# Two-layer modulated trunk with feed-forward, causal attention and gated linear recurrence

A Trainium2 kernel in Tile, and a series of changes to it. Each change is traced through the code, then its result is given.

The kernel records every load, matmul, activation and vector step of two layers as an `Op` in a `Program`, with dependencies taken from the reads and writes of `Buf` objects. `schedule` gives each operation a modelled start time and each buffer without a fixed address a place in a ring, a phase arena or one of eight PSUM banks, and the operations are then issued in that order. Weights and activations are split into a rounded high part and a low remainder, so that most products are three matmuls accumulated in one bank. Each sublayer ends in `down`, which accumulates the output projection over `k` in PSUM and lets VectorE add the gated result into the residual tiles `x[d]`. The sum of squares for the next RMS scale is taken beside it, and hooks work out the modulation vectors that are still to come.

## The inputs

The reference program's inputs, by name, type and shape:

~~~text
x: float32 [1, 256, 1024]
c: float32 [1, 1024]
mod_w: float32 [2, 1024, 9216]
mod_b: float32 [2, 9216]
norm_g: float32 [2, 3, 1024]
ffn_w_gu: float32 [2, 2, 1024, 5632]
ffn_w_down: float32 [2, 2, 2816, 1024]
sb_w_qkv: float32 [1, 1024, 3072]
sb_w_o: float32 [1, 1024, 1024]
lru_w_in: float32 [1, 1024, 2560]
lru_conv_w: float32 [1, 4, 1280]
lru_conv_b: float32 [1, 1280]
lru_w_r: float32 [1, 10, 128, 128]
lru_b_r: float32 [1, 1280]
lru_w_i: float32 [1, 10, 128, 128]
lru_b_i: float32 [1, 1280]
lru_lambda: float32 [1, 1280]
lru_w_out: float32 [1, 1280, 1024]
final_norm_g: float32 [1024]
~~~

## The kernel

This version passes the check below. Parts that the changes do not touch are left out, as marked.

~~~python
from contextlib import ExitStack
import concourse.bass as bass
import concourse.tile as tile
from concourse import mybir
from concourse._compat import with_exitstack
F32 = mybir.dt.float32
F32R = mybir.dt.float32r
BF16 = mybir.dt.bfloat16
AF = mybir.ActivationFunctionType
ALU = mybir.AluOpType
PSUM = bass.MemoryType.PSUM
P = 128
T = 256
TX = T + 2
D = 1024
KD = D // P
DFF = 2816
NF = DFF // P
DR = 1280
NR = DR // P
NB = NR // 2
S = 384
EPS = 1e-6
NEG = -1e30
LRU_C = 8.0
MAC = 0.5
CH = 2048
HALF = 1024
SQ = 8
NFIRST = 2
LAT0 = 950.0
SMALL = (0, 7)
OFF_NG = 0
OFF_MB = OFF_NG + 6 * KD
OFF_FG = OFF_MB + 2 * 9 * KD
OFF_CW = OFF_FG + KD
OFF_CB = OFF_CW + 4 * NR
OFF_BR = OFF_CB + NR
OFF_BI = OFF_BR + NR
OFF_LAM = OFF_BI + NR
NPAR = OFF_LAM + NR
NP0 = OFF_MB + 3 * KD
TABLES = {
# ... lines 44 to 50 left out
TABLE_NS = 1283.0
CELL = P
LOOK, MARGIN = 6, 500.0
class Space:
    def __init__(self, name, cells, view, prev=()):
        self.name, self.cells, self.view, self.prev = name, cells, view, prev
        self.queue, self.head, self.live = [], 0, 0
        self.exclusive = False
        self.last = 0.0
        self.free = [0.0] * cells
    def fit(self, n):
        best = None
        for a in range(self.cells - n + 1):
            part = self.free[a : a + n]
            if None in part:
                continue
            t = max(part)
            if best is None or t < best[0]:
                best = (t, a)
        return best
    def drained(self):
        return self.head == len(self.queue) and self.live == 0
class Buf:
    def __init__(self, space=None, n=1, ap=None, name=""):
        self.space, self.n, self.fixed, self.name = space, n, ap, name
        self.at, self.uses, self.hist, self.all, self.users = None, 0, {}, [], []
    def __call__(self):
        return self.fixed if self.fixed is not None else self.space.view(self.at, self.n)
class Op:
    __slots__ = ("eng", "cost", "fn", "deps", "succ", "left", "ready", "allocs", "bufs", "table", "prio", "nominal",
                 "start", "end", "seq", "soft", "lat")
LAT = {"PE": 230.0, "ACT": 210.0, "DVE": 170.0, "DMA": 2000.0, "POOL": 200.0}
START = {"PE": 1170.0, "DVE": 2840.0, "ACT": 1960.0, "DMA": 1750.0}
SAME = {"PE": 0.0, "ACT": 140.0, "DVE": 60.0, "DMA": 0.0, "POOL": 100.0}
class Program:
    def __init__(self):
        self.ops, self.loads = [], {}
        self.pe = 0.0
    def op(self, eng, cost, fn, r=(), w=(), after=(), table=None, lat=None):
        o = Op()
        o.eng, o.cost, o.fn, o.table, o.lat = eng, cost, fn, table, lat
        o.deps, o.succ, o.allocs, o.seq = {}, [], [], len(self.ops)
        o.nominal = self.pe if eng == "PE" else None
        if eng == "PE":
            self.pe += cost
            self.last_pe = o
        bufs = set()
        for acc, write in ((r, False), (w, True)):
            for b in acc:
                b, part = b if isinstance(b, tuple) else (b, None)
                bufs.add(b)
                if write and b.space is not None and not b.hist:
                    o.allocs.append(b)
                    b.space.queue.append(b)
                parts = list(b.hist) if part is None else [part, None]
                for q in parts:
                    h = b.hist.get(q)
                    if h is None:
                        continue
                    if h[0] is not None:
                        o.deps[h[0]] = True
                    if write:
                        for x in h[1]:
                            o.deps.setdefault(x, False)
                if write:
                    if part is None:
                        b.hist = {None: [o, []]}
                    else:
                        b.hist[part] = [o, []]
                else:
                    b.hist.setdefault(part, [None, []])[1].append(o)
        for x in after:
            o.deps.setdefault(x, False)
        o.deps.pop(o, None)
        for b in bufs:
            b.uses += 1
            b.users.append(o)
            if b.space is not None and b.space.exclusive:
                for x in b.all:
                    if x.eng != eng:
                        o.deps[x] = True
                b.all.append(o)
        o.bufs = bufs
        self.ops.append(o)
        return o
    @staticmethod
    def lag(a, b, data):
        if a.eng == b.eng:
            return SAME[a.eng] if data else 0.0
        return (a.lat or LAT[a.eng]) if data else 100.0
    def schedule(self):
# ... lines 142 to 233 left out
        while len(order) < len(ops):
# ... lines 235 to 272 left out
            if o.eng == "ACT":
                if t - busy >= TABLE_NS and (gap is None or t - busy > gap[0]):
                    gap = (t - busy, o)
                if o.table is not None:
# ... lines 277 to 284 left out
            free[o.eng] = o.end
            if o.eng == "PE":
                late = t - o.nominal
            for b in o.allocs:
                sp = b.space
                sp.head += 1
                sp.live += 1
                b.at = sp.fit(b.n)[1]
                for i in range(b.at, b.at + b.n):
                    sp.free[i] = None
            for b in o.bufs:
                b.uses -= 1
                if b.uses == 0 and b.space is not None:
                    sp = b.space
                    sp.live -= 1
                    t = o.end + 120.0 if b.hist else o.end
                    b.rel = max(getattr(b, "rel", 0.0), t)
                    for i in range(b.at, b.at + b.n):
                        sp.free[i] = b.rel
                    sp.last = max(sp.last, b.rel)
                else:
                    b.rel = max(getattr(b, "rel", 0.0), o.end + 120.0)
            for s, data in o.succ:
                s.left -= 1
                s.ready = max(s.ready, o.end + self.lag(o, s, data))
                if not s.left:
                    cand[s.eng].append(s)
            order.append(o)
        return sorted(order, key=lambda o: o.start)
def c_act(n, psum=False, ptr=0):
    return (51.0 if psum else 93.0) + 0.8333 * n + 93.0 * ptr
def c_dve(n):
    return 68.0 + 1.042 * n
def c_mm(n, passes=3):
    return passes * (max(n, 256) / 2.4 + 2.5)
def c_dma(n):
    return n * P * 4 / 360.0 + 20.0
@with_exitstack
def trunk(ctx, tc, xT, cb, par, modw, gu0, gu, wdn, qk, wv, wo, win, wri, wout, out):
    nc = tc.nc
    act, dve, pe, pool, sp = nc.scalar, nc.vector, nc.tensor, nc.gpsimd, nc.sync
    ctx.enter_context(tc.manual_schedule())
    pr = Program()
    const = ctx.enter_context(tc.tile_pool(name="const", bufs=1))
    psum = ctx.enter_context(tc.tile_pool(name="ps", bufs=1, space=PSUM))
    def f32(ap):
        return ap.bitcast(F32)
    def ring(name, n, cols, dt=F32, pl=const):
        tiles = [pl.tile([P, cols], dt, tag=f"{name}{i}", name=f"{name}{i}") for i in range(n)]
        return Space(name, n, lambda at, _: tiles[at]), tiles
    banks, _ = ring("bank", 8, 512, pl=psum)
    banks.exclusive = True
    rawr, _ = ring("raw", 3, CH)
    modr, _ = ring("rawm", 3, D)
    whr, _ = ring("wh", 7, HALF, F32R)
    wlr, _ = ring("wl", 7, HALF, F32R)
    hxr, _ = ring("hx", 20, TX, F32R)
    sqr, _ = ring("sq", 2, T)
    ssqr, _ = ring("ssq", 2, T)
    rmsr, _ = ring("rms", 1, T)
    rstr, _ = ring("rst", 1, T)
    hpr, _ = ring("hpre", 3, T)
    bcr, _ = ring("bc", 4, 2)
    tr, _ = ring("tr", 2, T)
    sgr, _ = ring("sg", 3, T)
    ar, at = ring("a", 3, T)
    xbr, xbt = ring("xb", 2, T + 4)
    phase = {"tiles": None, "stack": None, "now": -1}
    phases = []
    def new_phase(r_cells, f_cells):
        k = len(phases)
        prev = phases[-1]["spaces"] if phases else ()
        ph = {"size": (r_cells, f_cells)}
        def view(which):
            def v(at, n):
                enter(k)
                return phase["tiles"][which][:, at * CELL : (at + n) * CELL]
            return v
        ph["spaces"] = tuple(
            Space(f"ph{k}{n}", c, view(i), prev) for i, (n, c) in enumerate((("r", r_cells), ("f", f_cells))))
        phases.append(ph)
        return ph["spaces"]
    def enter(k):
        if phase["now"] == k:
            return
        assert phase["now"] == k - 1
        if phase["stack"] is not None:
            phase["stack"].close()
        st = ExitStack()
        pl = st.enter_context(tc.tile_pool(name=f"ph{k}", bufs=1, reuse_waits="tile"))
        tiles = []
        for n, c, dt in zip("rf", phases[k]["size"], (F32R, F32)):
            tiles.append(pl.tile([P, c * CELL], dt, name=f"arena{n}{k}") if c else None)
        phase.update(tiles=tiles, stack=st, now=k)
    def fixed(name, cols, dt=F32):
        return const.tile([P, cols], dt, tag=name, name=name)
# ... lines 381 to 410 left out
    def col(off, n=1):
        return pars()[:, off : off + n]
    def dma(dst, src, n, w, after=(), lat=None):
        return pr.op("DMA", c_dma(n), lambda: sp.dma_start(dst(), src), w=w, after=after, lat=lat)
    def A(o, i, f, n, r, w, table=None, psum=False, ptr=0, after=(), **kw):
        def fn():
            act.activation(o(), i(), f, **{k: (v() if callable(v) else v) for k, v in kw.items()})
        return pr.op("ACT", c_act(n, psum, ptr), fn, r, w, after, table)
    def V(fn, n, r, w, cost=None, ptr=0):
        return pr.op("DVE", cost or c_dve(n) + 62.0 * ptr, fn, r, w)
    def load(src, n, name, chain=None, size=HALF):
# ... lines 422 to 426 left out
        for a in range(0, n, size):
# ... lines 428 to 432 left out
            def fh(h=h, a=a, m=m):
                act.activation(h()[:, :m], raw()[:, a : a + m], AF.Copy)
            def fl(h=h, lo=lo, a=a, m=m):
                dve.tensor_tensor(lo()[:, :m], raw()[:, a : a + m], f32(h()[:, :m]), ALU.subtract)
            pr.op("ACT", c_act(m), fh, [(raw, part)], [h])
# ... lines 438 to 440 left out
    class Acc:
        def __init__(self, name):
            self.b = Buf(banks, name=name)
            self.started = False
        def group(self, part, o, w, wc, xs, xc, stop, parts=(None,), passes=(0, 1, 2)):
            b = self.b
            start = not self.started
            self.started = True
            wh, wl = w
            xh, xl = xs
            def fn():
                seq = ((wh, xh), (wh, xl), (wl, xh))
                for n, i in enumerate(passes):
                    u, v = seq[i]
                    pe.matmul(o(b()), wc(u()), xc(v()), start=start and n == 0, stop=stop and n == len(passes) - 1,
                              skip_group_check=True)
            n = xs_n[0]
            rd = [wh, wl] + [(t, q) for t in (xh, xl) for q in parts]
            if not start:
                rd.append((b, "start"))
            wr = [(b, part)] + ([(b, "start")] if start else [])
            return pr.op("PE", c_mm(n, len(passes)), fn, rd, wr)
    xs_n = [T]
    def group32(acc, part, o, w, wc, x32, xc, n, stop):
        b = acc.b
        start = not acc.started
        acc.started = True
        pr.op("PE", c_mm(n, 4), lambda: pe.matmul(o(b()), wc(w()), xc(x32()), start=start, stop=stop, skip_group_check=True),
              [w, x32] + ([] if start else [(b, "start")]), [(b, part)] + ([(b, "start")] if start else []))
    def group(acc, part, o, w, wc, xs, xc, n, stop, parts=(None,)):
        xs_n[0] = n
        return acc.group(part, o, w, wc, xs, xc, stop, parts)
    mraw, mfin = {}, {}
    def mod_tile(l, s, w, t, after=(), lat=None):
        key = (l, s, w)
        if key not in mraw:
            mraw[key] = Buf(ap=fixed(f"mr{l}{s}{w}", KD))
            mfin[key] = Buf(ap=fixed(f"mf{l}{s}{w}", KD))
        m = mraw[key]
        raw = Buf(modr)
        load_ = dma(raw, modw[l, (s * 3 + w) * KD + t], D, [raw], after, lat)
        def fn():
            dve.scalar_tensor_tensor(raw(), raw(), 1.0, cact(), ALU.mult, ALU.mult, accum_out=m()[:, t : t + 1])
        V(fn, D, [raw, cact], [raw, (m, t)])
        return load_
    def mod_final(l, s, w, t0=0, n=KD):
        m, f = mraw[l, s, w], mfin[l, s, w]
        b = OFF_MB + (l * 9 + s * 3 + w) * KD + t0
        rr = [(m, t) for t in range(t0, t0 + n)]
        ww = [(f, t) for t in range(t0, t0 + n)]
        pp = [(pars, 0)] if l == s == 0 else [pars]
        mi = lambda: m()[:, t0 : t0 + n]
        fo = lambda: f()[:, t0 : t0 + n]
        if w == 0:
            V(lambda: dve.tensor_tensor(fo(), mi(), col(b, n), ALU.add), n, rr + pp, ww)
            return
        V(lambda: dve.tensor_tensor(mi(), mi(), col(b, n), ALU.add), n, rr + pp, rr)
        if w == 1:
            g = OFF_NG + (l * 3 + s) * KD + t0
            V(lambda: dve.scalar_tensor_tensor(fo(), mi(), 1.0, col(g, n), ALU.add, ALU.mult), n, rr + pp, ww)
        else:
            wt = MAC if s != 1 else 1.0
            V(lambda: dve.tensor_scalar(fo(), mi(), 1.0, wt, ALU.add, ALU.mult), n, rr, ww)
    ssq, hcur, gcur = {}, {}, {}
    def add_square(gen, d):
        if d == 0:
            q = ssq[gen] = Buf(ssqr)
            A(q, x[d], AF.Square, T, [x[d]], [q])
            return
        q = Buf(sqr)
        A(q, x[d], AF.Square, T, [x[d]], [q])
        a = ssq[gen]
        if gen == "end" and d >= KD - 2:
            ssq[gen] = (a if isinstance(a, tuple) else (a,)) + (q,)
        else:
            V(lambda: dve.tensor_tensor(a(), a(), q(), ALU.add), T, [q, a], [a])
    def rstd(gen):
        qs = ssq.pop(gen)
        qs = qs if isinstance(qs, tuple) else (qs,)
        b = Buf(banks)
        for i, q in enumerate(qs):
            pr.op("PE", c_mm(T, 4), lambda i=i, q=q: pe.matmul(b()[:, :T], ones, q(), start=i == 0, stop=i == len(qs) - 1),
                  [q] + [b] * (i > 0), [b])
        r = Buf(rmsr)
        o = Buf(rstr)
        A(r, lambda: b()[:, :T], AF.Ln, T, [b], [r], table="lnexp", psum=True, ptr=1, bias=eps_t, scale=1.0 / D)
        A(o, r, AF.Exp, T, [r], [o], table="lnexp", scale=-0.5)
        return o
    def scaled(gen, d):
        gs, sh = mfin[gen + (1,)], mfin[gen + (0,)]
        hi, lo = Buf(hxr), Buf(hxr)
        gcur.setdefault(gen, []).append((hi, lo))
        c = slice(d, d + 1)
        shc = lambda: sh()[:, c].to_broadcast([P, 2])
        A(lambda: hi()[:, T:], shc, AF.Copy, 2, [(sh, d)], [(hi, 1)])
        V(lambda: dve.tensor_tensor(lo()[:, T:], shc(), f32(hi()[:, T:]), ALU.subtract), 2, [(sh, d), (hi, 1)], [(lo, 1)])
        A(lambda: hi()[:, :T], x[d], AF.Copy, T, [x[d], (gs, d)], [(hi, 0)], ptr=1, scale=lambda: gs()[:, c])
        V(lambda: dve.scalar_tensor_tensor(lo()[:, :T], x[d](), gs()[:, c], f32(hi()[:, :T]), ALU.mult, ALU.subtract), T,
          [x[d], (gs, d), (hi, 0)], [(lo, 0)], ptr=1)
    def norm_chunk(gen, d, q):
        gs, sh = mfin[gen + (1,)], mfin[gen + (0,)]
        hp, hi, lo = Buf(hpr), Buf(hxr), Buf(hxr)
        hcur.setdefault(gen, []).append((hi, lo))
        c = slice(d, d + 1)
        V(lambda: dve.scalar_tensor_tensor(hp(), x[d](), gs()[:, c], q(), ALU.mult, ALU.mult), T, [x[d], (gs, d), q], [hp], ptr=1)
        A(lambda: hi()[:, :T], hp, AF.Identity, T, [hp, (sh, d)], [hi], ptr=1, bias=lambda: sh()[:, c])
        V(lambda: dve.scalar_tensor_tensor(lo()[:, :T], hp(), sh()[:, c], f32(hi()[:, :T]), ALU.add, ALU.subtract), T,
          [hp, (sh, d), hi], [lo], ptr=1)
    def norm(gen, q):
        for d in range(KD):
            norm_chunk(gen, d, q)
    def down(l, s, nxt, srcs, ys, nlast, hook=None, post=None, n32=0):
        accs = [Acc(f"acc_{l}_{s}_{i}") for i in range(5)]
        place = [(accs[d // 2], d % 2) for d in range(7)] + [(accs[4], 0)]
        gate = mfin[l, s, 2]
        n = len(srcs)
        ws = []
        def step(d, k):
            acc, j = place[d]
            y, yc = ys(k)
            o = lambda b: b[:, j * T : (j + 1) * T]
            if k < 2 * n32:
                c0 = (k % 2) * D + d * P
                group32(acc, j, o, ws[k], lambda u: u[:, c0 : c0 + P], y, lambda v: v[:, yc], T, False)
            else:
                group(acc, j, o, ws[k], lambda u: u[:, d * P : (d + 1) * P], y, lambda v: v[:, yc], T, k == 2 * n - 1)
        def residual(d):
            acc, j = place[d]
            def fn():
                dve.scalar_tensor_tensor(x[d](), acc.b()[:, j * T : (j + 1) * T], gate()[:, d : d + 1], x[d](), ALU.mult,
                                         ALU.add)
            V(fn, T, [(acc.b, j), (gate, d), x[d]], [x[d]], ptr=1)
            add_square(nxt, d)
            if nxt != "end":
                scaled(nxt, d)
            else:
                A(x[d], x[d], AF.Copy, T, [x[d], pars], [x[d]], ptr=1, scale=lambda: col(OFF_FG + d))
        for c in range(n):
            if c < n32:
                raw = Buf(rawr)
                dma(raw, srcs[c], CH, [raw])
                ws += [raw, raw]
            else:
                ws += load(srcs[c], CH, f"dn_{l}_{s}_{c}")
            if hook is not None:
                hook(c)
            if c < n - nlast:
                for d in range(KD):
                    for k in (2 * c, 2 * c + 1):
                        step(d, k)
            if post is not None:
                post(c)
        for ds in ((0, 1), (2, 3), (4, 5), (6,), (7,)):
# ... lines 594 to 596 left out
            for d in ds:
                residual(d)
    def up(acc, ws, hx_):
        for k in range(KD):
            for g in range(2):
                c0 = (k % 4) * 256 + g * P
                group(acc, (g, 0), lambda b, g=g: b[:, g * T : (g + 1) * T], ws[k // 4],
                      lambda u, c0=c0: u[:, c0 : c0 + P], hx_[k], lambda v: v[:, :T], T, k == KD - 1)
    def up_first(gen, ws, scale=(1.0, 1.0)):
        gx = gcur.pop(gen)
        accs = {}
        for i, w in enumerate(ws):
            if i == 1:
                q = rstd(gen)
            accs[i] = [Acc(f"first_{gen}_{i}_{g}") for g in range(2)]
            for k in range(KD):
                for g in range(2):
                    c0 = (k % 4) * 256 + g * P
                    group(accs[i][g], 0, lambda b: b[:, :TX], w[k // 4], lambda u, c0=c0: u[:, c0 : c0 + P], gx[k],
                          lambda v: v, TX, k == KD - 1, parts=(0, 1))
        def evict(i, g):
            b, t, c = accs[i][g].b, Buf(tr), Buf(bcr)
            V(lambda: dve.tensor_scalar(c()[:, :1], b()[:, T : T + 1], scale[g], None, ALU.mult), 1, [b], [c])
            V(lambda: dve.scalar_tensor_tensor(t(), b()[:, :T], scale[g], q(), ALU.mult, ALU.mult), T, [b, q], [t])
            return t, c, lambda: c()[:, :1]
# ... lines 622 to 624 left out
    def swiglu_tile(acc, y):
        b = acc.b
        sg, a = Buf(sgr), Buf(ar)
        A(sg, lambda: b()[:, :T], AF.Silu, T, [(b, (0, 0))], [sg], table="silu", psum=True)
        V(lambda: dve.tensor_tensor(a(), b()[:, T:], sg(), ALU.mult), T, [(b, (1, 0)), sg], [a])
        split(y, a, T)
    def split(y, a, n):
        A(y[0], a, AF.Copy, n, [a], [y[0]])
        V(lambda: dve.tensor_tensor(y[1](), a(), f32(y[0]()), ALU.subtract), n, [a, y[0]], [y[1]])
    def ffn(l, s, nxt, hook):
        j = 2 * l + (s == 2)
        R, F = new_phase(2 * NF * 2, 0)
        ys = []
        def tile_out():
            ys.append((Buf(R, 2), Buf(R, 2)))
            return ys[-1]
# ... lines 641 to 644 left out
            def early(k, w):
                if k < KD:
                    last[:] = [mod_tile(0, 0, w, k, last, LAT0)]
                    if k == 0 and w == 0:
                        chained(lambda: pars()[:, :NP0], par[:, :NP0], NP0, [(pars, 0)])
                        mod_final(0, 0, 1, k, 1)
                    if k or w == 0:
                        mod_final(0, 0, w, k, 1)
# ... lines 653 to 659 left out
                def chain(dst, src, n, w):
                    chained(dst, src, n, w)
                    done[0] += n
                    if done[0] % HALF == 0:
                        early(k + 1, 2 - done[0] // HALF)
# ... lines 665 to 674 left out
            def first_out(g, gr, gc, u, ur, uc):
                sg, a = Buf(sgr), Buf(ar)
                A(sg, g, AF.Silu, T, [g, gr], [sg], table="silu", ptr=1, bias=gc)
                V(lambda: dve.scalar_tensor_tensor(a(), u(), uc(), sg(), ALU.add, ALU.mult), T, [u, ur, sg], [a], ptr=1)
                split(tile_out(), a, T)
# ... lines 680 to 688 left out
    def attention(l, s, nxt, hook):
        R, F = new_phase(88, 24)
# ... lines 691 to 698 left out
        def v_load(fp):
            vs[fp] = (Acc(f"v{fp}"), load(wv[fp], CH, f"v{fp}"))
        def v_mm(fp, tb):
            acc, w = vs[fp]
            for k in range(KD):
# ... lines 704 to 708 left out
                acc.started = True
                def fn(start=start, k=k, hh=hh, hl=hl, wh=wh, wl=wl, c0=c0, b=b):
                    o = b()[:, tb * T : (tb + 1) * T]
                    for n, (u, v) in enumerate(((hh, wh), (hh, wl), (hl, wh))):
                        pe.matmul(o, u()[:, tb * P : (tb + 1) * P], v()[:, c0 : c0 + 256], start=start and n == 0,
                                  stop=k == KD - 1 and n == 2, skip_group_check=True)
                pr.op("PE", c_mm(T), fn, [wh, wl, hh, hl] + ([] if start else [(b, "start")]),
                      [(b, tb)] + ([(b, "start")] if start else []))
        def v_out(fp):
            acc, _ = vs[fp]
            b = acc.b
            y = Buf(R, 4, name=f"vh{fp}"), Buf(R, 4, name=f"vl{fp}")
            rd = [(b, 0), (b, 1)]
            A(y[0], b, AF.Copy, 512, rd, [y[0]], psum=True)
            V(lambda: dve.tensor_tensor(y[1](), b(), f32(y[0]()), ALU.subtract), 512, rd + [y[0]], [y[1]])
            vs[fp] = y
        def q_load(f):
            return load(qk[f], CH, f"qk{f}")
        def q_proj(f):
            if f == 0:
                firsts.append(up_first((l, s), [q_load(i) for i in range(NFIRST)], (0.125, 1.0)))
            y = qs[f] = Buf(R, 4, name=f"qh{f}"), Buf(R, 4, name=f"ql{f}")
            if f < NFIRST:
                def put(g, t, rd, c):
                    cols = slice(g * T, (g + 1) * T)
                    A(lambda: y[0]()[:, cols], t, AF.Identity, T, [t, rd], [(y[0], g)], ptr=1, bias=c)
                    V(lambda: dve.scalar_tensor_tensor(y[1]()[:, cols], t(), c(), f32(y[0]()[:, cols]), ALU.add,
                                                       ALU.subtract), T, [t, rd, (y[0], g)], [(y[1], g)])
                for g, v in enumerate(next(firsts[0])):
                    put(g, *v)
                return
            acc = Acc(f"qk{f}")
            up(acc, q_load(f), hcur[l, s])
            def put2(g, scale):
                b, rd = acc.b, (acc.b, (g, 0))
                cols = slice(g * T, (g + 1) * T)
                A(lambda: y[0]()[:, cols], lambda: b()[:, cols], AF.Copy, T, [rd], [(y[0], g)], psum=True, scale=scale)
                V(lambda: dve.scalar_tensor_tensor(y[1]()[:, cols], b()[:, cols], scale, f32(y[0]()[:, cols]), ALU.mult,
                                                   ALU.subtract), T, [rd, (y[0], g)], [(y[1], g)])
            for g in range(2):
                put2(g, (0.125, 1.0)[g])
        W2 = 2 * S
        BL = (slice(0, T), slice(T, S))
        def blk(ap, i):
            return ap.rearrange("p (e s) -> p e s", e=2)[:, :, BL[i]]
        def hd(ap, e):
            return ap[:, e * S : (e + 1) * S]
        def scores(f):
            qh, ql = qs.pop(f)
            zs[f] = Buf(banks), Buf(banks)
            u = Buf(F, 6, name=f"u{f}")
            def head(e):
                b = zs[f][e]
                rows = slice(e * 64, (e + 1) * 64)
                def fn():
                    for i, (kc, qc) in enumerate(((slice(T, T + P), slice(0, T)), (slice(T + P, 2 * T), slice(P, T)))):
                        for n, (u, v) in enumerate(((qh, qh), (qh, ql), (ql, qh))):
                            pe.matmul(b()[:, BL[i]], u()[rows, kc], v()[rows, qc], start=n == 0 and i == 0, stop=False,
                                      skip_group_check=True)
                    diag = b().rearrange("p (e t) -> p e t", e=2)[:, :, :P]
                    pe.matmul(diag, ident, mask.rearrange("p (e t) -> p e t", e=2), start=False, stop=True,
                              skip_group_check=True)
                pr.op("PE", 2 * c_mm(T) + c_mm(T, 1), fn, [qh, ql], [b])
                A(lambda: hd(u(), e), lambda: b()[:, :S], AF.Abs, S, [b], [(u, e)], psum=True)
            for e in range(2):
                head(e)
            A(u, u, AF.Exp, W2, [u], [u], table="lnexp", scale=-1.0)
            A(u, u, AF.Ln, W2, [u], [u], table="lnexp", bias=1.0)
            for e in range(2):
                V(lambda e=e, b=zs[f][e]: dve.scalar_tensor_tensor(hd(u(), e), b()[:, :S], 0.0, hd(u(), e), ALU.max, ALU.add),
                  S, [zs[f][e], (u, e)], [(u, e)])
            y = ws_[f] = Buf(R, 6, name=f"sh{f}"), Buf(R, 6, name=f"sl{f}")
            split(y, u, W2)
        def sums(f):
            sp_ = ws_.pop(f)
            w = Buf(F, 6, name=f"w{f}")
            def head(e):
                b = zs[f][e]
                def fn():
                    for q in sp_:
                        pe.matmul(b()[:, :S], ntri, hd(q(), e), start=False, stop=False, skip_group_check=True)
                    for j, q in enumerate(sp_):
                        pe.matmul(b()[:, P:T], none_, hd(q(), e)[:, T:], start=False, stop=j == 1, skip_group_check=True)
                pr.op("PE", c_mm(S, 2) + c_mm(P, 2), fn, list(sp_), [b])
                A(lambda: hd(w(), e), lambda: b()[:, :S], AF.Exp, S, [b], [(w, e)], table="lnexp", psum=True)
            for e in range(2):
                head(e)
            zs.pop(f)
            y = os_[f] = Buf(R, 6, name=f"wh{f}"), Buf(R, 6, name=f"wl{f}")
            split(y, w, W2)
        def values(f):
            wh, wl = os_.pop(f)
            vh, vl = vs[f // 2]
            b = Buf(banks)
            def fn():
                for tb in range(2):
                    vc = slice(tb * T + (f % 2) * P, tb * T + (f % 2 + 1) * P)
                    o = b() if tb == 0 else b().rearrange("p (e t) -> p e t", e=2)[:, :, P:]
                    for i, (u, v) in enumerate(((vh, wh), (vh, wl), (vl, wh))):
                        pe.matmul(o, u()[:, vc], blk(v(), tb), start=tb == 0 and i == 0, stop=i == 2,
                                  skip_group_check=True)
            pr.op("PE", c_mm(512) + c_mm(T), fn, [vh, vl, wh, wl], [b])
            oh, ol = os_[f] = Buf(R, 2, name=f"oh{f}"), Buf(R, 2, name=f"ol{f}")
            for e in range(2):
                rows = slice(e * 64, (e + 1) * 64)
                bi = lambda e=e, rows=rows: b()[rows, e * T : (e + 1) * T]
                A(lambda rows=rows: oh()[rows, :], bi, AF.Copy, T, [b], [(oh, e)], psum=True)
                V(lambda rows=rows, bi=bi: dve.tensor_tensor(ol()[rows, :], bi(), f32(oh()[rows, :]), ALU.subtract), T,
                  [b, (oh, e)], [(ol, e)])
        def v_proj(fp):
            v_load(fp)
            for tb in range(2):
                v_mm(fp, tb)
            v_out(fp)
# ... lines 823 to 832 left out
        def tail(c):
            if c == 0:
                values(6)
                sums(7)
            if c == 1:
                values(7)
        down(l, s, nxt, [wo[:, 2 * c : 2 * c + 2, :].rearrange("p k d -> p (k d)") for c in range(4)],
             lambda k: (os_[k], slice(0, T)), 2, lambda c: hook(8 + c), tail)
    def rglru(l, s, nxt):
        N32 = 1
        R, F = new_phase(8 * (NB - N32), 86)
        xc, rr, th, gt, sig, wg, firsts = {}, {}, {}, {}, [], {}, []
        def of(t, n):
            return t[n // 2], n % 2, slice((n % 2) * T, (n % 2 + 1) * T)
        def conv(n, evict):
            xb = Buf(xbr)
            evict(n % 2, xb)
            if n % 2 == 0:
                xc[n // 2] = Buf(F, 4)
            c, e, cs = of(xc, n)
            V(lambda: dve.tensor_scalar(c()[:, cs], xb()[:, 1 : 1 + T], col(OFF_CW + n), col(OFF_CB + n), ALU.mult,
                                        ALU.add), T, [xb, pars], [(c, e)], ptr=2)
            for tap in range(1, 4):
                V(lambda tap=tap: dve.scalar_tensor_tensor(c()[:, cs], xb()[:, 1 + tap : 1 + tap + T],
                                                           col(OFF_CW + tap * NR + n), c()[:, cs], ALU.mult, ALU.add), T,
                  [xb, pars, (c, e)], [(c, e)], ptr=1)
# ... lines 859 to 889 left out
                def evict(e, xb):
                    t, rd, c = ts[e]
                    A(lambda: xb()[:, 4:], t, AF.Identity, T, [t, rd], [xb], ptr=1, bias=c)
# ... lines 893 to 895 left out
                def evict(e, xb):
                    A(lambda: xb()[:, 4:], lambda: acc.b()[:, e * T : (e + 1) * T], AF.Copy, T, [(acc.b, (e, 0))], [xb],
                      psum=True)
            for e in range(2):
                conv(2 * n2 + e, evict)
        def gate_proj(n2):
            acc = Acc(f"gt{n2}")
            up(acc, load(win[0, n2], CH, f"gt{n2}"), hcur[l, s])
            b = acc.b
            g = gt[n2] = Buf(F, 4)
            A(g, b, AF.Copy, 2 * T, [(b, (0, 0)), (b, (1, 0))], [g], psum=True)
# ... lines 907 to 915 left out
        def decay(n2):
            r, t, q = rr[n2], th[n2], Buf(F, 4)
            for e in range(2):
                n, cs = 2 * n2 + e, slice(e * T, (e + 1) * T)
                exps.append(A(lambda cs=cs: r()[:, cs], lambda cs=cs: r()[:, cs], AF.Exp, T, [(r, e), nsp], [(r, e)],
                              table="exp", ptr=1, scale=lambda n=n: nsp()[:, n : n + 1], after=sig))
            A(q, r, AF.Square, 2 * T, [(r, 0), (r, 1)], [q])
            tt = [(t, 0), (t, 1)]
            V(lambda: dve.scalar_tensor_tensor(t(), q(), 1.0, t(), ALU.add, ALU.mult), 2 * T, [q] + tt, tt)
        def scan(n2):
            r, t, c = rr[n2], th[n2], xc[n2]
            tt, cc = [(t, 0), (t, 1)], [(c, 0), (c, 1)]
            sqs.append(A(t, t, AF.Sqrt, 2 * T, tt, tt, table="sqrt", after=exps))
            V(lambda: dve.tensor_tensor(c(), c(), t(), ALU.mult), 2 * T, cc + tt, cc)
            for e in range(2):
                cs = slice(e * T, (e + 1) * T)
                V(lambda cs=cs: dve.tensor_tensor_scan(t()[:, cs], r()[:, cs], c()[:, cs], 0.0, ALU.mult, ALU.add), T,
                  [(c, e), (r, e)], [(t, e)])
# ... lines 934 to 956 left out
    def final():
        q = rstd("end")
        def put(d0, n):
            o = xall[:, d0 * T : (d0 + n) * T].rearrange("p (d t) -> p d t", d=n)
            V(lambda: dve.tensor_tensor(o, o, q().unsqueeze(1).to_broadcast([P, n, T]), ALU.mult), n * T,
              x[d0 : d0 + n] + [q], x[d0 : d0 + n])
            pr.op("DMA", c_dma(n * T), lambda: sp.dma_start(out[:, d0 : d0 + n, :], o), x[d0 : d0 + n], [])
        for d0, n in ((0, 1), (1, 1), (2, 2), (4, 2), (6, 1), (7, 1)):
            put(d0, n)
    last = []
    def chained(dst, src, n, w):
        last[:] = [dma(dst, src, n, w, last, LAT0)]
    def first_loads():
        c, b = Buf(modr), [Buf(banks), Buf(banks)]
        total = Buf(ssqr)
        def square(d):
# ... lines 973 to 976 left out
            else:
                A(q, x[d + 1], AF.Square, T, [x[d + 1]], [q])
            def add(a, b):
                V(lambda: dve.tensor_tensor(a(), a(), b(), ALU.add), T, [a, b], [a])
            if d == KD - 2:
# ... lines 982 to 987 left out
        for d in range(0, KD, 2):
            o = xall[:, d * T : (d + 2) * T].rearrange("p (d t) -> p d t", d=2)
            chained(lambda o=o: o, xT[:, d : d + 2, :], 2 * T, x[d : d + 2])
            if d == 0:
                last[:] = [pr.op("DMA", 450.0, lambda: sp.dma_start(c()[:1, :], cb), [], [c], last, lat=LAT0 - 440.0)]
                for h in range(2):
                    cs = slice(h * 512, (h + 1) * 512)
                    pr.op("PE", 4 * 427.0, lambda h=h, cs=cs: pe.matmul(b[h]()[:, :], ones[:1, :], c()[:1, cs], start=True,
                                                                        stop=True), [c], [b[h]])
                    A(lambda cs=cs: cact()[:, cs], b[h], AF.Silu, 512, [b[h]], [(cact, h)], table="silu", psum=True)
            square(d)
    first_loads()
    parts = [(0, 0, 2), (0, 1, 1), (0, 1, 0), (0, 1, 2), (0, 2, 1), (0, 2, 0), (0, 2, 2)]
    parts += [(1, i, w) for i in range(3) for w in (1, 0, 2)]
    todo = [(key, t) for key in parts for t in range(KD)]
    rate = {0: (1.5, SQ, 30), 1: (1.5, 0, 9), 2: (1.3, 0, 32), 3: (1.3, 0, 32)}
    due = {0: 24, 1: 48, 2: 72, 3: len(todo)}
    def hook(ph):
        r, lo, hi = rate[ph]
        done = [0.0]
        def fn(pos):
            if pos < lo:
                return
            done[0] += r * (pos - done[1] if len(done) > 1 else 1)
            done[1:] = [pos]
            while todo and (done[0] >= 1.0 or (pos >= hi and len(parts) * KD - len(todo) < due[ph])):
                done[0] -= 1.0
                key, t = todo.pop(0)
                mod_tile(*key, t, after=[pr.last_pe])
                if t == KD - 1:
                    mod_final(*key)
        return fn
    ffn(0, 0, (0, 1), hook(0))
    attention(0, 1, (0, 2), hook(1))
    ffn(0, 2, (1, 0), hook(2))
    ffn(1, 0, (1, 1), hook(3))
    rglru(1, 1, (1, 2))
    assert not todo
    ffn(1, 2, "end", lambda f: None)
    final()
    order = pr.schedule()
    for o in order:
        for t in pr.loads.get(o, []):
            act.preload_act_table_set(TABLES[t])
        o.fn()
    phase["stack"].close()
def _layout(i):
    import numpy as np
    def cols(v):
        return np.asarray(v).reshape(-1, P).T
    c = np.ascontiguousarray
    a = {}
    a["xT"] = c(i["x"].reshape(T, KD, P).transpose(2, 1, 0))
    a["cb"] = c(i["c"].reshape(1, D))
    a["par"] = c(np.concatenate(
        [cols(i[n]) for n in ("norm_g", "mod_b", "final_norm_g", "lru_conv_w", "lru_conv_b", "lru_b_r", "lru_b_i",
                              "lru_lambda")], axis=1))
    a["modw"] = c(i["mod_w"].transpose(0, 2, 1)).reshape(2, 9 * KD, P, D)
    gu = i["ffn_w_gu"].reshape(4, KD, P, 2, NF, P)
    a["gu0"] = c(gu[0, :, :, :, :SQ].transpose(0, 1, 3, 2, 4)).reshape(KD, P, SQ * 2 * P)
    a["gu"] = c(gu.transpose(0, 4, 2, 1, 3, 5)).reshape(4, NF, P, CH)
    a["wdn"] = c(i["ffn_w_down"].reshape(4, NF, P, D).transpose(0, 2, 1, 3))
    w = i["sb_w_qkv"].reshape(KD, P, 3, 8, P)
    a["qk"] = c(w[:, :, :2].transpose(3, 1, 0, 2, 4)).reshape(8, P, CH)
    a["wv"] = c(w[:, :, 2].reshape(KD, P, 4, 2 * P).transpose(2, 1, 0, 3)).reshape(4, P, CH)
    a["wo"] = c(i["sb_w_o"].reshape(KD, P, D).transpose(1, 0, 2))
    w = i["lru_w_in"].reshape(KD, P, 2, NR // 2, 2 * P)
    a["win"] = c(w.transpose(2, 3, 1, 0, 4)).reshape(2, NR // 2, P, CH)
    w = np.stack([i["lru_w_r"].reshape(NR, P, P), i["lru_w_i"].reshape(NR, P, P)], axis=1)
    a["wri"] = c(w.transpose(2, 0, 1, 3)).reshape(P, NR, 2 * P)
    a["wout"] = c(i["lru_w_out"].reshape(NR, P, D).transpose(1, 0, 2))
    return a
_INS = ["xT", "cb", "par", "modw", "gu0", "gu", "wdn", "qk", "wv", "wo", "win", "wri", "wout"]
def kernel(**inputs):
# ... lines 1062 to 1064 left out
    laid = _layout({k: np.asarray(v) for k, v in inputs.items()})
    nc = bacc.Bacc("TRN2", target_bir_lowering=False, num_devices=1)
    arrays, args = {}, []
    for name in _INS:
        a = laid[name]
        arrays[f"in_{name}"] = a
        args.append(nc.dram_tensor(f"in_{name}", a.shape, mybir.dt.from_np(a.dtype), kind="ExternalInput").ap())
    args.append(nc.dram_tensor("out_0", (P, KD, T), F32, kind="ExternalOutput").ap())
# ... lines 1073 to 1078 left out
~~~

## The check

Each version is built for the chip and then run in the instruction-level simulator with its race detector on. The run must end, and the outputs must be finite and agree with the reference within bounds. A version can fail by a data race (a PSUM bank conflict among them), a semaphore race, a deadlock, NaN or inf, wrong values, a read of memory that it has not written, or a refusal by the build. The simulator fills memory that was never written with NaN and refuses most reads of bytes that still belong to an earlier tile. Tile gives a tile its slot at its first write; tiles of one tag take their slots in the order in which the code first writes them, while other ready work may be reordered; a deadlock over slots is found when the kernel is built.

## Change 1, to the kernel above

~~~diff
--- before.py
+++ after.py
@@ -79,7 +79,7 @@
 class Op:
     __slots__ = ("eng", "cost", "fn", "deps", "succ", "left", "ready", "allocs", "bufs", "table", "prio", "nominal",
                  "start", "end", "seq", "soft", "lat")
-LAT = {"PE": 230.0, "ACT": 210.0, "DVE": 170.0, "DMA": 2000.0, "POOL": 200.0}
+LAT = {"PE": 230.0, "ACT": 210.0, "DVE": 170.0, "DMA": 3500.0, "POOL": 200.0}
 START = {"PE": 1170.0, "DVE": 2840.0, "ACT": 1960.0, "DMA": 1750.0}
 SAME = {"PE": 0.0, "ACT": 140.0, "DVE": 60.0, "DMA": 0.0, "POOL": 100.0}
 class Program:
@@ -316,7 +316,7 @@
 def c_dve(n):
     return 68.0 + 1.042 * n
 def c_mm(n, passes=3):
-    return passes * (max(n, 256) / 2.4 + 2.5)
+    return (432.0 if passes == 4 else 117.8 * passes) * max(n, 256) / 256
 def c_dma(n):
     return n * P * 4 / 360.0 + 20.0
 @with_exitstack
@@ -757,21 +757,26 @@
             qh, ql = qs.pop(f)
             zs[f] = Buf(banks), Buf(banks)
             u = Buf(F, 6, name=f"u{f}")
-            def head(e):
+            def masked(e):
                 b = zs[f][e]
-                rows = slice(e * 64, (e + 1) * 64)
                 def fn():
-                    for i, (kc, qc) in enumerate(((slice(T, T + P), slice(0, T)), (slice(T + P, 2 * T), slice(P, T)))):
-                        for n, (u, v) in enumerate(((qh, qh), (qh, ql), (ql, qh))):
-                            pe.matmul(b()[:, BL[i]], u()[rows, kc], v()[rows, qc], start=n == 0 and i == 0, stop=False,
-                                      skip_group_check=True)
                     diag = b().rearrange("p (e t) -> p e t", e=2)[:, :, :P]
-                    pe.matmul(diag, ident, mask.rearrange("p (e t) -> p e t", e=2), start=False, stop=True,
+                    pe.matmul(diag, ident, mask.rearrange("p (e t) -> p e t", e=2), start=True, stop=False,
                               skip_group_check=True)
-                pr.op("PE", 2 * c_mm(T) + c_mm(T, 1), fn, [qh, ql], [b])
-                A(lambda: hd(u(), e), lambda: b()[:, :S], AF.Abs, S, [b], [(u, e)], psum=True)
+                pr.op("PE", c_mm(T, 1), fn, [], [b])
+            zb = zs[f]
+            def products():
+                for i, (kc, qc) in enumerate(((slice(T, T + P), slice(0, T)), (slice(T + P, 2 * T), slice(P, T)))):
+                    for n, (v, w) in enumerate(((qh, qh), (qh, ql), (ql, qh))):
+                        for e in range(2):
+                            rows = slice(e * 64, (e + 1) * 64)
+                            pe.matmul(zb[e]()[:, BL[i]], v()[rows, kc], w()[rows, qc], start=False,
+                                      stop=i == 1 and n == 2, skip_group_check=True)
             for e in range(2):
-                head(e)
+                masked(e)
+            pr.op("PE", 730.0, products, [qh, ql], list(zb))
+            for e in range(2):
+                A(lambda e=e: hd(u(), e), lambda b=zs[f][e]: b()[:, :S], AF.Abs, S, [zs[f][e]], [(u, e)], psum=True)
             A(u, u, AF.Exp, W2, [u], [u], table="lnexp", scale=-1.0)
             A(u, u, AF.Ln, W2, [u], [u], table="lnexp", bias=1.0)
             for e in range(2):
~~~

This change alters the DMA latency and matmul cost figures, and in `scores` issues the mask matmul first in each bank, followed by one operation interleaving both heads' products. Two things are to be checked: whether `start=True` on `diag` alone leaves the written-bits that every later `start=False` matmul needs, and whether `products`, listing both banks of `zb`, is ordered correctly against `masked` and the `AF.Abs` reads.

In `masked`, `diag` names columns 0–127 and 256–383 of a 512-column bank, on all 128 partitions. The Trainium skill's PSUM page says that a first matmul clears the bits of the whole 2 KiB bank on the quadrants it writes and sets those of its own columns. `products` then writes `BL[0]`, columns 0–255, and `BL[1]`, columns 256–383. Over the mask columns its terms add; columns 128–255 have clear bits, so the first term overwrites and the next two add. All 384 columns of `b()[:, :S]` end up written.

Each `masked` operation stands in its bank's `hist` under `None`. `products` writes `list(zb)`, so it depends on both and replaces both entries. Each `AF.Abs` reads `zs[f][e]` and so depends on `products`; the defaults `e=e` and `b=zs[f][e]` tie each pair of lambdas to its own head and bank. In `products`, rows 0–63 go only to `zb[0]` and rows 64–127 only to `zb[1]`, so its two row tiles never share a bank. The new figures enter `cost` and `lag`, which move modelled times, and with them the issue order, and leave `deps`, which that order follows, unchanged.

Verdict: it passes the check.

Result: the version passed the check.

## Change 2, to the kernel above

This one passes the check and is taken as given; a later change starts from it.

~~~diff
--- before.py
+++ after.py
@@ -501,6 +501,15 @@
         else:
             wt = MAC if s != 1 else 1.0
             V(lambda: dve.tensor_scalar(fo(), mi(), 1.0, wt, ALU.add, ALU.mult), n, rr, ww)
+    def blocks(n, h):
+        return lambda ap: ap.rearrange("p (h c e) -> p c h e", h=h, e=n)
+    def halves(n):
+        return lambda ap: ap.rearrange("p (c h e) -> p h c e", h=2, e=n)
+    plain = lambda ap: ap
+    MIRRORED = (plain, blocks(16, 2), blocks(8, 2), blocks(4, 2), blocks(2, 2), blocks(16, 4), halves(16), halves(4))
+    ORDERS = {(0, 2): (blocks(16, 2), lambda ap: ap.rearrange("p (c h e) -> p h c e", h=2, e=16)),
+              (1, 0): (halves(16), lambda ap: ap.rearrange("p (h c e) -> p c h e", h=2, e=16)),
+              (1, 2): (blocks(2, 2), lambda ap: ap.rearrange("p (c h e) -> p h c e", h=2, e=2))}
     ssq, hcur, gcur = {}, {}, {}
     def add_square(gen, d):
         if d == 0:
~~~

## Change 3, on top of change 2

~~~diff
--- before.py
+++ after.py
@@ -567,17 +567,31 @@
         def step(d, k):
             acc, j = place[d]
             y, yc = ys(k)
-            o = lambda b: b[:, j * T : (j + 1) * T]
+            if (l, s) == (0, 0):
+                yo = wo_ = MIRRORED[k % len(MIRRORED)]
+            else:
+                yo, wo_ = ORDERS.get((l, s), (plain, plain))[0], plain
+            o = lambda b: wo_(b[:, j * T : (j + 1) * T])
             if k < 2 * n32:
                 c0 = (k % 2) * D + d * P
                 group32(acc, j, o, ws[k], lambda u: u[:, c0 : c0 + P], y, lambda v: v[:, yc], T, False)
             else:
-                group(acc, j, o, ws[k], lambda u: u[:, d * P : (d + 1) * P], y, lambda v: v[:, yc], T, k == 2 * n - 1)
+                group(acc, j, o, ws[k], lambda u: u[:, d * P : (d + 1) * P], y, lambda v: yo(v[:, yc]), T, k == 2 * n - 1)
         def residual(d):
             acc, j = place[d]
             def fn():
-                dve.scalar_tensor_tensor(x[d](), acc.b()[:, j * T : (j + 1) * T], gate()[:, d : d + 1], x[d](), ALU.mult,
-                                         ALU.add)
+                i, t = acc.b()[:, j * T : (j + 1) * T], x[d]()
+                parts = [(t, i)]
+                if (l, s) in ORDERS:
+                    i = ORDERS[l, s][1](i)
+                    if (l, s) == (1, 0):
+                        t = t.rearrange("p (c h e) -> p c h e", h=2, e=16)
+                        parts = [(t[:, :, h, :], i[:, :, h, :]) for h in range(2)]
+                    else:
+                        t = t.rearrange("p (h c e) -> p h c e", h=2, e=i.shape[3])
+                        parts = [(t[:, h], i[:, h]) for h in range(2)]
+                for t, i in parts:
+                    dve.scalar_tensor_tensor(t, i, gate()[:, d : d + 1], t, ALU.mult, ALU.add)
             V(fn, T, [(acc.b, j), (gate, d), x[d]], [x[d]], ptr=1)
             add_square(nxt, d)
             if nxt != "end":
~~~

This change makes `down` permute columns of the moving operand and of the accumulator through `MIRRORED` or `ORDERS`, and makes `residual` read the accumulator in two permuted parts for the sublayers in `ORDERS`. Two things are to be checked: whether each `ORDERS` view in `residual` inverts the order that `yo` gave the bank, and whether `yo` and `wo_` put every token in one column across all `k` for `(0, 0)`.

For `(0, 2)`, `blocks(16, 2)` streams token 128h + 16c + e as element 32c + 16h + e, and `wo_` is `plain`, so that element number is its bank column. In `residual`, `i[:, h]` at (c, e) is column 32c + 16h + e, and `t[:, h]` at (c, e) is token 128h + 16c + e. For `(1, 2)`, `i.shape[3]` is 2: token 128h + 2c + e lies in column 4c + 2h + e, on both sides. For `(1, 0)`, `halves(16)` puts token 32c + 16h + e in column 128h + 16c + e, and `i[:, :, h, :]` meets `t[:, :, h, :]` at that token. The two `parts` are disjoint and hold 128 tokens each, so all 256 are updated once.

For `(0, 0)`, `yo` and `wo_` are one view. Element m of the operand is token π(m), and element m of the bank view is column π(m), so token t lands in column t whatever `k` selects. Every view covers the 256 columns once. `(0, 0)` is not in `ORDERS`, so `residual` keeps `parts = [(t, i)]` and reads plain columns.

Verdict: it passes the check.

Result: the version passed the check.

## Change 4, on top of change 3

~~~diff
--- before.py
+++ after.py
@@ -576,7 +576,7 @@
                 c0 = (k % 2) * D + d * P
                 group32(acc, j, o, ws[k], lambda u: u[:, c0 : c0 + P], y, lambda v: v[:, yc], T, False)
             else:
-                group(acc, j, o, ws[k], lambda u: u[:, d * P : (d + 1) * P], y, lambda v: yo(v[:, yc]), T, k == 2 * n - 1)
+                group(acc, j, o, ws[k], lambda u: u[:, d * P : (d + 1) * P], y, lambda v: v[:, yc], T, k == 2 * n - 1)
         def residual(d):
             acc, j = place[d]
             def fn():
~~~

This change makes the `group` call in `down` read the moving operand in plain order, while the accumulator view through `wo_` and the permuted reads in `residual` stay. Two things are to be checked: whether the `ORDERS` views in `residual` match the column order the matmuls write, and whether all matmuls of `(0, 0)` place a given token in the same bank column.

For `(0, 2)`, `wo_` is `plain` and the operand is now `v[:, yc]`, so bank column m holds token m. `residual` still applies `ORDERS[l, s][1]`: `i[:, h]` at (c, e) is column 32c + 16h + e, and it is added to token 128h + 16c + e. With h = 0, c = 1, e = 0, token 16 receives column 32, which is token 32's result. The same mismatch stands in `(1, 0)`, where token 16 receives column 128, and in `(1, 2)`, where token 2 receives column 4.

For `(0, 0)`, the operand is plain too, while `wo_` changes with `k`. At `k` = 0 token 16 is written to column 16. At `k` = 1 `blocks(16, 2)` sends element 16, with c = 0, h = 1, e = 0, to column 128, where token 128's first product already stands. The sums mix tokens, and `residual` reads them in plain order. This second fault is met first, since `ffn(0, 0, (0, 1), hook(0))` updates `x[d]` before `ffn(0, 2, (1, 0), hook(2))` reads it. Both leave finite but wrong values in the output.

Verdict: it gives wrong values.

Result: the version gave wrong values.

~~~text
output 0 (1, 256, 1024): relative error 6.459e-01 (under 2e-2 is asked for); farthest at (0, 49, 825): 0.49838992953300476 for 9.936762809753418
~~~
